# A change to a kernel

A Trainium2 kernel in Tile. Each change is traced through the code before it is run; then its result is given, and at the end why.

## The inputs

From the reference program:

~~~python
D_MODEL = 1024
BATCH = 1
SEQ = 256
DEPTH = 1
GLA_HEADS = 4
GLA_DK = D_MODEL // 2 // GLA_HEADS
GLA_DV = D_MODEL // GLA_HEADS
GLA_LOWRANK = 16
GLA_TAU = 16.0
GLA_CHUNK = 64
FNET_GROUPS = 4
FNET_GW = D_MODEL // 8
MEM_LEN = 256
MEM_HEADS = 4
MEM_HD = D_MODEL // 8
N_BRANCH = 3
N_EXPERTS = 32
TOP_K = 4
D_FF = D_MODEL
SWIGLU_LIMIT = 7.0
SWIGLU_ALPHA = 1.702
MOE_BLOCK = 256
LN_EPS = 1e-5
RMS_EPS = 1e-6
DN_ALPHA = (2.0 * DEPTH) ** 0.25
DN_BETA = (8.0 * DEPTH) ** -0.25
QK_W = GLA_HEADS * GLA_DK
V_W = GLA_HEADS * GLA_DV
R_W = V_W
FN_W = FNET_GROUPS * FNET_GW
MQ_W = MEM_HEADS * MEM_HD
GATE_W = N_BRANCH * D_MODEL
IN_SIZES = (QK_W, QK_W, V_W, R_W, GLA_LOWRANK, GLA_LOWRANK, FN_W, MQ_W, GATE_W)
IN_WIDTH = sum(IN_SIZES)
kernel_name = "hybrid_gla_fnet_memxattn_moe_encoder"
~~~

The reference program's inputs, by name, type and shape:

~~~text
x: float32 [1, 256, 1024]
mem: float32 [1, 256, 1024]
ln_in_g: float32 [1024]
ln_in_b: float32 [1024]
ln_mem_g: float32 [1024]
ln_mem_b: float32 [1024]
w_in: float32 [1, 1024, 7200]
b_in: float32 [1, 7200]
w_decay_f: float32 [1, 16, 512]
b_decay_f: float32 [1, 512]
w_decay_b: float32 [1, 16, 512]
b_decay_b: float32 [1, 512]
gla_norm_g: float32 [1, 256]
w_br_gla: float32 [1, 1024, 1024]
w_br_fnet: float32 [1, 512, 1024]
w_br_mem: float32 [1, 512, 1024]
w_mem_kv: float32 [1, 1024, 1024]
w_out: float32 [1, 1024, 1024]
b_out: float32 [1, 1024]
ln1_g: float32 [1, 1024]
ln1_b: float32 [1, 1024]
w_router: float32 [1, 1024, 32]
b_router: float32 [1, 32]
w_gu: float32 [1, 32, 1024, 2048]
b_gu: float32 [1, 32, 2048]
w_down: float32 [1, 32, 1024, 1024]
b_down: float32 [1, 32, 1024]
ln2_g: float32 [1, 1024]
ln2_b: float32 [1, 1024]
~~~

## The kernel

This version passes the check below. Parts that the changes do not touch are left out, as marked.

~~~python
import math
from contextlib import ExitStack
import numpy as np
import concourse.bass as bass
import concourse.tile as tile
from concourse import mybir
from concourse._compat import with_exitstack
F32 = mybir.dt.float32
F32R = mybir.dt.float32r
U32 = mybir.dt.uint32
AF = mybir.ActivationFunctionType
ALU = mybir.AluOpType
AX = mybir.AxisListType
PSUM = bass.MemoryType.PSUM
D = 1024
S = 256
H = 4
NE = 32
ALPHA = 2.0 ** 0.25
LN_EPS = 1e-5
RMS_EPS = 1e-6
QSCALE = 128.0 ** -0.5
def shape_constants():
# ... lines 24 to 27 left out
    before = (i[:, None] < i[None, :]) * 1.0
    ones = np.ones((128, 128))
    rows = np.tile(np.eye(NE), (4, 1))
# ... lines 31 to 39 left out
    pos = np.concatenate([cpos[0], cpos[1], spos[0], spos[1]], 1)
    return {"c_keep": keep.astype(np.float32), "c_mix": mix.astype(np.float32), "c_pos": pos.astype(np.float32)}
class Ctx:
    pass
class Rstd:
    def __init__(self, K, v, eps, n):
        sm = K.small
        self.K, self.n = K, n
        self.ve = sm.tile([128, 8], F32, name="ve", tag="sm")[:, :n]
        self.y = sm.tile([128, 8], F32, name="rsy", tag="sm")[:, :n]
        K.nc.vector.tensor_scalar(self.ve, v, eps, None, ALU.add)
        K.nc.gpsimd.tensor_tensor(self.y, self.ve, K.mhalf[:, :n], ALU.pow)
    def end(self):
        nc, ve, y = self.K.nc, self.ve, self.y
        t = self.K.small.tile([128, 8], F32, name="rst", tag="sm")[:, :self.n]
        if self.n == 1:
            nc.vector.scalar_tensor_tensor(t, y, ve, y, ALU.mult, ALU.mult)
        else:
            nc.vector.tensor_tensor(t, y, y, ALU.mult)
            nc.vector.tensor_tensor(t, t, ve, ALU.mult)
        nc.vector.tensor_scalar(t, t, -0.5, 1.5, ALU.mult, ALU.add)
        nc.vector.tensor_tensor(y, y, t, ALU.mult)
        return y
def rstd(K, v, eps, n):
    return Rstd(K, v, eps, n).end()
def ln_stats(K, x):
    nc, sm = K.nc, K.small
    st = sm.tile([128, 2, 6], F32, name="bst", tag="st")
    for j in range(2):
        nc.vector.bn_stats(st[:, j], x[:, j * 512:(j + 1) * 512])
    mv = sm.tile([128, 2], F32, name="bmv", tag="mv")
    nc.vector.bn_aggr(mv, st)
    return mv
def ln_apply(K, x, mv, r, g, b, out, cut=D):
    nc = K.nc
    if cut < D:
        c = slice(cut, D)
        t = K.small.tile([128, 8], F32, name="nmr", tag="sm")[:, 0:1]
        nc.vector.scalar_tensor_tensor(t, mv[:, 0:1], -1.0, r, ALU.mult, ALU.mult)
# ... lines 79 to 81 left out
    if cut:
        c = slice(0, cut)
        nc.vector.scalar_tensor_tensor(out[:, c], x[:, c], mv[:, 0:1], g[:, c], ALU.subtract, ALU.mult)
        nc.vector.scalar_tensor_tensor(out[:, c], out[:, c], r, b[:, c], ALU.mult, ALU.add)
def layer_norm(K, x, g, b, out):
    mv = ln_stats(K, x)
    ln_apply(K, x, mv, rstd(K, mv[:, 1:2], LN_EPS, 1), g, b, out, 768)
def split(K, src, hi, lo):
    K.nc.scalar.activation(hi, src, AF.Copy)
    K.nc.vector.tensor_tensor(lo, src, hi.bitcast(F32), ALU.subtract)
class Split:
    def __init__(self, hi, lo):
        self.hi, self.lo = hi, lo
    def at(self, k, sl=slice(0, S)):
        return self.hi[k // 4][:, k % 4, sl], self.lo[k // 4][:, k % 4, sl]
def transpose_split(K, x, tau, T, j):
    nc = K.nc
    ps = K.ps.tile([128, 4, 128], F32, name="tps", tag="ms")
    for c in range(4):
        nc.tensor.transpose(ps[:, c], x[:, (j * 4 + c) * 128:(j * 4 + c + 1) * 128], K.ident)
    sl = slice(tau * 128, tau * 128 + 128)
    split(K, ps, T.hi[j][:, :, sl], T.lo[j][:, :, sl])
def mm3(K, out, w, x, first, last):
    nc = K.nc
    (wh, wl), (xh, xl) = w, x
    nc.tensor.matmul(out, wh, xh, start=first, stop=False)
    nc.tensor.matmul(out, wh, xl, start=False, stop=False)
    nc.tensor.matmul(out, wl, xh, start=False, stop=last)
def load_w(K, W, c0, n, kn, eng=None):
    w = K.wraw.tile([128, 2048], F32, name="wraw", tag="wraw")[:, :kn * n].rearrange("p (k n) -> p k n", k=kn)
    (eng or K.nc.sync).dma_start(w, W[:, c0:c0 + n].rearrange("(k p) n -> p k n", p=128))
    return w
def split_w(K, w):
    m, n = w.shape[1:]
    parts = []
    for name in ("whi", "wlo"):
        t = K.wspl.tile([128, 1024], F32R, name=name, tag=name)[:, :m * n]
        parts.append(t.rearrange("p (m n) -> p m n", m=m))
    split(K, w, *parts)
    return parts
class Background:
    def __init__(self, wait):
        self.todo, self.debt = [], -wait
    def add(self, gen):
        self.todo.append(gen)
    def step(self):
        while self.todo:
            try:
                return next(self.todo[0])
            except StopIteration:
                self.todo.pop(0)
        return None
    def tick(self, us):
        self.debt = min(self.debt + us, 4.0)
        while self.debt > 0:
            c = self.step()
            if c is None:
                return
            self.debt -= c
    def finish(self, gen):
        while gen in self.todo:
            self.step()
@with_exitstack
def mixer(ctx: ExitStack, K, A):
    tc, nc = K.tc, K.nc
    pool = lambda name, bufs: ctx.enter_context(tc.tile_pool(name=name, bufs=bufs))
    P = {n: pool(n, bufs) for n, bufs in (("o", 4), ("wraw", 3), ("n", 2), ("m", 4), ("mone", 1), ("wspl", 4), ("g", 2))}
    K.pool, K.wraw, K.wspl, one = P, P["wraw"], P["wspl"], P["mone"]
    K.ps = ctx.enter_context(tc.tile_pool(name="mps", bufs=4, space=PSUM))
    bg = Background(K.WAIT)
    TICK = K.TICK
    def at(name, shape=(4, S), dt=F32, tag="m"):
        return K.pool[tag].tile([128, *shape], dt, name=name, tag="a")
    def split_tiles(name, n, tag):
        return Split(*[[at(f"{name}{part}{j}", dt=F32R, tag=tag) for j in range(n)] for part in "hl"])
    def late(ap, src):
        nc.sync.dma_start(ap, src)
    def load_bc(name, ap, tag):
        t = at(name, (D,), tag=tag)
        late(t, ap[None, :].broadcast_to([128, D]))
        return t
    w_in, b_in = A["w_in"][0], A["b_in"][0]
    hs = K.h1
    nc.scalar.preload_act_table_set("natural_log_exp_and_others")
    first = K.early.tile([128, 4, D], F32, name="first", tag="ring0")
# ... lines 167 to 174 left out
    cm = one.tile([128, 384], F32, name="cm")
    chan, amask = cm[:, 0:128], [cm[:, 128:256], cm[:, 256:384]]
    brow = one.tile([64, 128], F32, name="brow")
    bT = one.tile([128, 64], F32, name="bT")
    blr = one.tile([32, 1], F32, name="blr")
    lrT = one.tile([33, S], F32, name="lrT")
    nc.gpsimd.memset(brow, 0.0)
    nc.gpsimd.memset(lrT[32:33], 1.0)
    hTt = K.early.tile([128, 4, 4, S], F32R, name="hT", tag="ring3")
    hT = Split([hTt[:, 0], hTt[:, 1]], [hTt[:, 2], hTt[:, 3]])
    part = K.early.tile([128, 4, D], F32, name="parts", tag="ring2")
    part2 = K.early.tile([128, 4, D], F32, name="parts2", tag="ring4")
    part3 = K.early.tile([128, 4, D], F32, name="parts3", tag="ring5")
    def at_part(i, shape=(4, S), part=part):
        names = "abc"[:len(shape)]
        return part[:, i].rearrange(f"p ({' '.join(names)}) -> p {' '.join(names)}", **dict(zip(names[1:], shape[1:])))
    for ap, src in ((blr, b_in[3072:3104].rearrange("(p c) -> p c", c=1)),
                    (brow[0:24], b_in[0:3072].rearrange("(c p) -> c p", p=128)),
# ... lines 193 to 195 left out
        nc.scalar.dma_start(ap, src)
    half = [slice(0, 512), slice(512, 768), slice(768, D)]
    V, act, gp = nc.vector, nc.scalar, nc.gpsimd
    with tc.manual_schedule(engines={mybir.EngineType.DVE, mybir.EngineType.PE, mybir.EngineType.Activation}):
        idle = K.ps.tile([128, 128], F32, name="idle", tag="ms")
# ... lines 201 to 207 left out
        for tau, r in enumerate((r0, r1)):
            rs_[tau] = r.end()
            c = half[2]
            t = K.small.tile([128, 8], F32, name="nmr", tag="sm")[:, 0:1]
# ... lines 212 to 217 left out
        for tau in range(2):
            c = half[0]
            V.scalar_tensor_tensor(hs[tau][:, c], hs[tau][:, c], rs_[tau], b[:, c], ALU.mult, ALU.add)
        for tau in range(2):
# ... lines 222 to 231 left out
    gla = K.early.tile([128, 4, D], F32, name="gla", tag="ring0")
# ... lines 233 to 237 left out
    def project_T(W, c0, nch, X, kn, evac, first=None):
        m = 16 // kn
        for u in range(0, nch, m):
            wu = first[u // m] if first else load_w(K, W, c0 + u * 128, m * 128, kn)
            for pr in range(0, m, 2):
                w = wu[:, :, pr * 128:pr * 128 + 256]
                ps = K.ps.tile([128, 2, S], F32, name="pj", tag="pj")
# ... lines 245 to 251 left out
    def project_tok(W, c0, X, evac, last=False, eng=None):
        ws = [load_w(K, W, c0 + half * 256, 256, 8) for half in range(2)]
        ps = [K.ps.tile([128, 2, 256], F32, name="pj", tag="pj") for _ in range(2)]
        def run(tau, half, parts):
            sl = slice(tau * 128, tau * 128 + 128)
            for k in range(8):
                hi, lo = parts[k // 4]
                mm3(K, ps[tau][:, half], X.at(k, sl), (hi[:, k % 4], lo[:, k % 4]), k == 0, k == 7)
        allp = []
        for half in range(2):
            parts = [split_w(K, ws[half][:, i * 4:i * 4 + 4]) for i in range(2)]
            allp.append(parts)
            run(0, half, parts)
            bg.tick(TICK)
            if not last:
                run(1, half, parts)
                bg.tick(TICK)
        if last:
            K.order = tc.manual_schedule(engines={mybir.EngineType.DVE, mybir.EngineType.PE})
            K.order.__enter__()
        evac(0, ps[0].rearrange("p c n -> p (c n)"))
# ... lines 273 to 276 left out
    ps = K.ps.tile([128, 2, S], F32, name="pj", tag="pj")
# ... lines 278 to 281 left out
    psb = K.ps.tile([128, 64], F32, name="psb", tag="ms")
# ... lines 283 to 286 left out
    for tau in range(2):
# ... lines 288 to 291 left out
    def mem_norm_gen():
        ms = []
        for x in xm:
            ms.append(ln_stats(K, x))
            yield 1.4
        rs = [rstd(K, m[:, 1:2], LN_EPS, 1) for m in ms]
        yield 0.8
        for tau in range(2):
            ln_apply(K, xm[tau], ms[tau], rs[tau], gm, bm, xm[tau], 0)
            yield 0.1
    def mem_turn_gen():
        for tau in range(2):
            for j in range(2):
                transpose_split(K, xm[tau], tau, mT, j)
                yield 0.7
# ... lines 307 to 311 left out
    def decay_gen():
        for d in range(2):
            la = at_part(d, part=part3)
            for hp in range(2):
                ps = K.ps.tile([128, 2, S], F32, name="lps", tag="ms")
# ... lines 317 to 327 left out
                yield 0.7
            r = slice(None) if d == 0 else slice(None, None, -1)
            flat = la.rearrange("p h s -> p (h s)")
            cum[d] = at_part(d, (D,))
# ... lines 332 to 336 left out
    def ev_qk(c, ps):
        for j in range(2):
            cc = c + j
            if cc < 4:
                nc.vector.tensor_scalar(qT[:, cc], ps[:, j], bT[:, cc:cc + 1], QSCALE, ALU.add, ALU.mult)
            else:
                nc.scalar.activation(kT[:, cc - 4], ps[:, j], AF.Identity, bias=bT[:, cc:cc + 1])
    project_T(w_in, 0, 8, hT, 8, ev_qk, wq)
    qin, kin, cross = [None] * 2, [None] * 2, [None] * 2
    shift = None
    def gla_gen():
        for d in range(2):
            c3 = cum[d].rearrange("p (n c) -> p n c", c=128)
            c4 = cum[d].rearrange("p (h t c) -> p h t c", t=2, c=128)
            src, dst = (0, 1) if d == 0 else (1, 0)
            mid, end = (63, 127) if d == 0 else (64, 0)
            x = cross[d] = at(f"x{d}", (2, H, 128), tag="o")
            q4 = qT.rearrange("p h (t c) -> p h t c", t=2)
# ... lines 355 to 378 left out
    for u in range(2):
        sl = slice(u * 512, (u + 1) * 512)
        project_tok(w_in, 1024 + u * 512, hT,
                    lambda tau, ps: nc.vector.tensor_tensor(v[tau][:, sl], ps, bv[:, sl], ALU.add))
# ... lines 383 to 394 left out
    def ev_mk(c, ps):
        nc.vector.tensor_copy(mkT[:, c:c + 2], ps)
    def ev_id(dst, bcol):
        def ev(c, ps):
            for j in range(2):
                nc.scalar.activation(dst[:, c + j], ps[:, j], AF.Identity, bias=bT[:, bcol + c + j:bcol + c + j + 1])
        return ev
    project_T(w_in, 3616, 4, hT, 8, ev_id(mqT, 28))
    bg.finish(memg)
    project_T(A["w_mem_kv"][0], 0, 4, mT, 8, ev_mk)
    pT = [None, None]
    def attn_gen():
        for m in range(2):
            pT[m] = at(f"pT{m}", (H, S), tag="m")
        for tau in range(2):
            p = at_part(2 + tau, (H, 256))
            nm = K.small.tile([128, 8], F32, name="nm", tag="sm")
            sm = K.small.tile([128, 8], F32, name="smx", tag="sm")
            for hp in range(2):
                ps = K.ps.tile([128, 2, 256], F32, name="scps", tag="ms")
# ... lines 415 to 428 left out
            for m in range(2):
                ps = K.ps.tile([128, H, 128], F32, name="ptps", tag="ms")
# ... lines 431 to 439 left out
    project_T(w_in, 3104, 4, hT, 8, ev_id(fnT, 24))
    bg.finish(attng)
    os_ = [None, None]
    small = K.early.tile([128, 4, 4, S], F32R, name="small", tag="ring4")
    omT, yfT = [Split([small[:, i]], [small[:, i + 1]]) for i in (0, 2)]
    def inner_gen():
        att, attx = [], []
        for tau in range(2):
            sl = slice(tau * 128, tau * 128 + 128)
            both = at_part(tau, (2, H, 128))
            for d in range(2):
                ps = K.ps.tile([128, H, 128], F32, name="aps", tag="ms")
# ... lines 452 to 461 left out
        for d in range(2):
            ps = K.ps.tile([128, H, 128], F32, name="xps", tag="ms")
# ... lines 464 to 468 left out
        for tau in range(2):
            o = os_[tau] = at_part(tau, (H, 256))
            ss = K.small.tile([128, 8], F32, name="oss", tag="sm")[:, :H]
            for hp in range(2):
                ps = K.ps.tile([128, 2, 256], F32, name="ops", tag="ms")
                for j in range(2):
                    hh = hp * 2 + j
                    vs = slice(hh * 256, (hh + 1) * 256)
                    nc.tensor.matmul(ps[:, j], att[tau][:, hh], v[tau][:, vs], start=True, stop=False)
                    nc.tensor.matmul(ps[:, j], attx[1 - tau][:, hh], v[1 - tau][:, vs], start=False, stop=True)
                nc.scalar.activation(o[:, hp * 2:hp * 2 + 2], ps, AF.Copy)
                for j in range(2):
                    hh = hp * 2 + j
                    junk = one.tile([128, 256], F32, name="junk", tag="junk", bufs=1)
# ... lines 483 to 487 left out
    def om_gen():
        for hp in range(2):
            ps = K.ps.tile([128, 2, S], F32, name="omps", tag="ms")
            for j in range(2):
                hh = hp * 2 + j
                for m in range(2):
                    nc.tensor.matmul(ps[:, j], mv[:, m, hh * 128:hh * 128 + 128], pT[m][:, hh],
                                     start=m == 0, stop=m == 1)
            split(K, ps, omT.hi[0][:, hp * 2:hp * 2 + 2], omT.lo[0][:, hp * 2:hp * 2 + 2])
            yield 0.7
    def fnet_gen():
# ... lines 499 to 503 left out
        for tau in range(2):
            ps = K.ps.tile([128, 4, 128], F32, name="cdps", tag="ms")
# ... lines 506 to 515 left out
        for gp in range(2):
            ps = K.ps.tile([128, 2, S], F32, name="pdps", tag="ms")
            for j in range(2):
                for half, table, sl, to in ((0, cpos, slice(0, 129), slice(0, 129)), (1, spos, slice(1, 128), slice(129, S))):
                    for tau in range(2):
                        nc.tensor.matmul(ps[:, j, to], ab[tau][:, gp * 2 + j, half * 128:half * 128 + 128],
# ... lines 522 to 530 left out
    def residual_gen():
        bo = at_part(1, (D,), part3)
        late(bo, A["b_out"].broadcast_to([128, D]))
        for tau in range(2):
            nc.scalar.activation(hs[tau], hs[tau], AF.Copy, scale=ALPHA)
            nc.gpsimd.tensor_tensor(hs[tau], hs[tau], bo, ALU.add)
            yield 0
# ... lines 538 to 541 left out
    def ev_r(c, ps):
        dst = rs[c // 4]
        for j in range(2):
            cc = 16 + c + j
            nc.scalar.activation(dst[:, (c + j) % 4], ps[:, j], AF.Sigmoid, bias=bT[:, cc:cc + 1])
        for j in range(2):
            cc = 16 + c + j
            s = dst[:, (c + j) % 4]
            nc.vector.scalar_tensor_tensor(s, ps[:, j], bT[:, cc:cc + 1], s, ALU.add, ALU.mult)
    bg.finish(glag)
    project_T(w_in, 2048, 8, hT, 8, ev_r)
    oT = split_tiles("oT", 2, "o")
    def ot_gen():
        for tau in range(2):
            for j in range(2):
                ps = K.ps.tile([128, 4, 128], F32, name="otps", tag="ms")
                of = os_[tau].rearrange("p h v -> p (h v)")
                for c in range(4):
                    cc = j * 4 + c
                    nc.tensor.transpose(ps[:, c], of[:, cc * 128:cc * 128 + 128], K.ident)
                sl = slice(tau * 128, tau * 128 + 128)
                t = at("ot", (4, 128), tag="m")
                for c in range(2):
# ... lines 565 to 571 left out
    for bi in (1, 2, 0):
        if bi == 1:
            K.early_load(1)
        if bi == 2:
            bg.finish(resg)
            K.early_load(0)
        if bi == 0:
            K.early_load(5)
        gt = gates[bi] = []
        tiles = [at(f"gt{bi}{j}", tag="mn"[bi]) for j in range(2)] if bi != 2 else None
        def ev_g(c, ps):
            gt.append(tiles[c // 4][:, c % 4:c % 4 + 2] if tiles else K.ps.tile([128, 2, S], F32, name="gt2", tag="ms"))
            for j in range(2):
                cc = 32 + bi * 8 + c + j
                nc.scalar.activation(gt[c // 2][:, j], ps[:, j], AF.Sigmoid, bias=bT[:, cc:cc + 1])
        project_T(w_in, 4128 + bi * 1024, 8, hT, 8, ev_g)
    bg.finish(otg)
    K.early_load(2)
    mgT = [None, None]
    merged = gates[1]
    for bi, name, X, kn, gen in ((1, "w_br_fnet", yfT, 4, fnetg), (2, "w_br_mem", omT, 4, omg),
                                 (0, "w_br_gla", oT, 8, otg)):
        bg.finish(gen)
        def ev_y(c, ps):
            j = c // 4
# ... lines 597 to 611 left out
    st = [K.small.tile([128, 2, 6], F32, name=f"st{t}", tag="st") for t in range(2)]
    class Merged:
        @staticmethod
        def at(k, sl):
            return mgT[k // 4].at(k % 4, sl)
    for u in range(2):
        sl = slice(u * 512, (u + 1) * 512)
        if u == 0:
            K.early_load(4)
        def ev_o(tau, ps):
            nc.vector.tensor_tensor(hs[tau][:, sl], hs[tau][:, sl], ps, ALU.add)
            nc.vector.bn_stats(st[tau][:, u], hs[tau][:, sl])
            if u == 1:
                mv_ = K.small.tile([128, 2], F32, name="bmv", tag="mv")
                nc.vector.bn_aggr(mv_, st[tau])
                r = Rstd(K, mv_[:, 1:2], LN_EPS, 1)
                nc.vector.scalar_tensor_tensor(hs[tau], hs[tau], mv_[:, 0:1], g1, ALU.subtract, ALU.mult)
                nc.vector.scalar_tensor_tensor(hs[tau], hs[tau], r.end(), b1, ALU.mult, ALU.add)
        project_tok(A["w_out"][0], u * 512, Merged, ev_o, last=u == 1)
def new_unit(K, shape):
    i = K.slot_no % K.NRING
    K.slot_no += 1
    return (K.early if i in K.EARLY else K.ring[i]).tile([128, *shape], F32, name="wexp", tag=f"ring{i}")
def load_gu(K, A, p, i, w=None):
    if (p, i) in K.loaded:
        return K.loaded[p, i]
    w = K.loaded[p, i] = w or new_unit(K, (2, 2 * D))
    src = A["w_gu"][0, 2 * p + i % 2, i // 2 * 256:i // 2 * 256 + 256].rearrange("(p k) n -> p k n", p=128)
    K.tc.keep_in_program_order(K.nc.sync.dma_start(w, src))
    return w
def load_down(K, A, p, i):
    w = new_unit(K, (4, D))
    K.nc.sync.dma_start(w, A["w_down"][0, 2 * p + i % 2, i // 2 * 512:i // 2 * 512 + 512].rearrange(
        "(p k) n -> p k n", p=128))
    return w
def swiglu(nc, g, s, out, gate, up):
    nc.vector.tensor_scalar(g, gate, 7.0, None, ALU.min)
    nc.scalar.activation(s, g, AF.Sigmoid, scale=1.702)
    nc.vector.tensor_scalar(out, up, 7.0, -7.0, ALU.min, ALU.max)
    nc.vector.tensor_tensor(g, g, s, ALU.mult)
    nc.vector.scalar_tensor_tensor(out, out, 1.0, g, ALU.add, ALU.mult)
@with_exitstack
def moe(ctx, K, A):
    tc, nc = K.tc, K.nc
    h1 = K.h1
    K.ring = {i: ctx.enter_context(tc.tile_pool(name=f"ring{i}", bufs=1, reuse_waits="tile")) for i in (6, 8, 7, 9)}
    big = ctx.enter_context(tc.tile_pool(name="mbig", bufs=2, reuse_waits="tile"))
    one = ctx.enter_context(tc.tile_pool(name="mone", bufs=1, reuse_waits="tile"))
    ps = ctx.enter_context(tc.tile_pool(name="eps", bufs=2, space=PSUM, reuse_waits="tile"))
    gps = lambda: ps.tile([128, 512], F32, name="gps", tag="g", bufs=4)
    yps = lambda: ps.tile([128, 512], F32, name="yps", tag="y", bufs=2)
    mps = lambda: ps.tile([128, 512], F32, name="mps", tag="m", bufs=2)
    bias, wr, br = K.bias, K.wr, K.br
    mask = one.tile([128, 2, NE], F32, name="mask")
    wts, slot, sm = K.wts, K.slot, K.small
    iota = K.iota[:, :NE]
    top = []
    shp = [128, 2, 2, 64]
    def onehot(p, tau, P):
        sh = [128, 2, 64]
        nc.vector.tensor_tensor(P[:, tau], K.iota1[:, None, :].broadcast_to(sh),
                                slot[:, tau, 2 * p:2 * p + 2, None].broadcast_to(sh), ALU.is_equal)
    def pick(p, tau, P, t, j, last, first):
        for c in range(4):
            f0 = j * 512 + c // 2 * 256
            nc.tensor.matmul(t[:, c], h1[tau][:, f0 + c % 2:f0 + 256:2],
                             P[:, tau].rearrange("p e s -> p (e s)"), start=first and c == 0, stop=last,
                             skip_group_check=True)
    def new_P():
        return big.tile([128, 2, 2, 64], F32, name="P", tag="P", bufs=2)
    P0 = new_P()
    t0 = [mps().rearrange("p (c n) -> p c n", c=4) for _ in range(2)]
    hrT, lgs = [None, None], [None, None]
    def turn(tau):
        hrT[tau] = big.tile([128, 8, 128], F32, name="hrT", tag="xT")
        for j in range(2):
            t = yps().rearrange("p (c n) -> p c n", c=4)
            for c in range(4):
                nc.tensor.transpose(t[:, c], h1[tau][:, j * 4 + c::8], K.ident)
            nc.scalar.activation(hrT[tau][:, j * 4:j * 4 + 4], t, AF.Copy)
    def score(tau, ks):
        if not ks.start:
            lgs[tau] = gps()[:, :NE]
        for k in range(ks.start, ks.stop):
            nc.tensor.matmul(lgs[tau], hrT[tau][:, k], wr[:, k], start=k == 0, stop=k == 7)
    def choose(tau):
        lg = one.tile([128, NE], F32, name=f"lg{tau}")
        nc.vector.tensor_tensor(lg, lgs[tau], br, ALU.add)
        mx = one.tile([128, 8], F32, name=f"mx{tau}")
        ix = sm.tile([128, 8], U32, name="ix", tag="sm")
        xf = sm.tile([128, 8], F32, name="xf", tag="sm")
        nc.vector.max(mx, lg)
        nc.vector.max_index(ix, mx, lg)
        nc.vector.tensor_copy(xf, ix)
        eq = big.tile([128, NE, 4], F32, name="eq", tag="sel", bufs=2)
        nc.vector.tensor_tensor(eq, iota[:, :, None].broadcast_to([128, NE, 4]),
                                xf[:, None, :4].broadcast_to([128, NE, 4]), ALU.is_equal)
        nc.vector.reduce_sum(mask[:, tau], eq, AX.X)
        top.append((mx, eq))
    def place(tau):
        pp = gps()[:, :NE]
        if tau:
            nc.tensor.matmul(pp, K.ones, mask[:, 0], start=True, stop=False)
        nc.tensor.matmul(pp, K.before, mask[:, tau], start=tau == 0, stop=True)
        nc.vector.scalar_tensor_tensor(slot[:, tau], pp, 1.0, mask[:, tau], ALU.add, ALU.mult)
        onehot(0, tau, P0)
    idle = gps()[:, :128]
    def spin(n, out=None):
        for _ in range(n):
            ins = nc.tensor.matmul(idle if out is None else out, K.ident, K.ident, start=True, stop=True)
            if out is not None:
                tc.keep_in_program_order(ins)
    spin(2)
    turn(0)
    spin(2)
    score(0, slice(0, 8))
    spin(6)
    turn(1)
    spin(2)
    choose(0)
    score(1, slice(0, 4))
    place(0)
    score(1, slice(4, 8))
    choose(1)
    for j in range(2):
        pick(0, 0, P0, t0[j], j, False, True)
    place(1)
    for j in range(2):
        pick(0, 1, P0, t0[j], j, True, False)
    K.order.__exit__(None, None, None)
    def gather(p):
        if p:
            P = new_P()
            for tau in range(2):
                onehot(p, tau, P)
        else:
            P = P0
        xT = big.tile([128, 8, 128], F32, name="xT", tag="xT")
        for j in range(2):
            t = mps().rearrange("p (c n) -> p c n", c=4) if p else t0[j]
            for tau in range(2):
                if p:
                    pick(p, tau, P, t, j, tau == 1, tau == 0)
            nc.scalar.activation(xT[:, j * 4:j * 4 + 4], t, AF.Copy)
        return xT, P
    def weigh(p, P):
        t = gps()
        for tau in range(2):
            nc.tensor.transpose(t[:, tau * 128:tau * 128 + 128], P[:, tau].rearrange("p e s -> p (e s)"), K.ident)
        G = big.tile([128, S], F32R, name="G", tag="G", bufs=2)
        nc.scalar.activation(G, t[:, :S], AF.Copy)
        t = gps()
        for tau in range(2):
            nc.tensor.matmul(t[:, 0:2], P[:, tau].rearrange("p e s -> p (e s)"), wts[:, tau, 2 * p:2 * p + 2],
                             start=tau == 0, stop=tau == 1)
        w = big.tile([128, 1], F32, name="sw", tag="sw", bufs=2)
        for e in range(2):
            nc.scalar.activation(w[e * 64:e * 64 + 64], t[e * 64:e * 64 + 64, e:e + 1], AF.Copy)
        return G, w
    for p, k in [(p, k) for p in range(2) for k in range(8)][:K.NRING + 2]:
        if (p, k) not in ((0, 7), (1, 2)):
            load_gu(K, A, p, k)
    K.loaded[0, 7] = [big.tile([128, 2 * D], F32, name="wexp", tag=tag, bufs=1) for tag in ("work", "y")]
    for k, w in enumerate(K.loaded[0, 7]):
        nc.sync.dma_start(w, A["w_gu"][0, 1, 768:1024].rearrange("(p k) n -> p k n", p=128)[:, k])
    load_gu(K, A, 1, 2, K.res.tile([128, 2, 2 * D], F32, name="wexp", tag="sum", bufs=1))
    xT, P = gather(0)
    z = K.z = [None, None]
    for tau, (mx, eq) in enumerate(top):
        nm = sm.tile([128, 8], F32, name="nmx", tag="sm")
        nc.vector.tensor_scalar(nm[:, 0:1], mx[:, 0:1], -1.0, None, ALU.mult)
        ex = sm.tile([128, 8], F32, name="ex", tag="sm")
        su = sm.tile([128, 8], F32, name="su", tag="sm")
        nc.scalar.activation(ex[:, :4], mx[:, :4], AF.Exp, bias=nm[:, 0:1], accum_out=su[:, 0:1])
        nc.vector.reciprocal(su[:, 0:1], su[:, 0:1])
        nc.vector.tensor_scalar(ex[:, :4], ex[:, :4], su[:, 0:1], None, ALU.mult)
        nc.vector.tensor_tensor(eq, eq, ex[:, None, :4].broadcast_to([128, NE, 4]), ALU.mult)
        nc.vector.reduce_sum(wts[:, tau], eq, AX.X)
    cp = gps()[:1, :NE]
    for tau in range(2):
        nc.tensor.matmul(cp, K.ones[:, 0:1], mask[:, tau], start=tau == 0, stop=tau == 1)
    cm = sm.tile([128, 8], F32, name="cm", tag="sm")
    ci = one.tile([1, 1], mybir.dt.int32, name="ci")
    nc.vector.reduce_max(cm[:1, 0:1], cp, AX.X)
    nc.vector.tensor_copy(ci, cm[:1, 0:1])
    GU_ROWS = [(n * 32, 0) for n in range(4)]
    DN_ROWS = [(n * 32, 512) for n in range(2)]
    def add_bias(acc, p, at, first):
        t = big.tile([128, 2, 64], F32, name="sel", tag="sel", bufs=2)
        nc.gpsimd.tensor_copy(t, K.rows[:, 2 * p:2 * p + 2, None].broadcast_to([128, 2, 64]))
        for ac, (r0, c0) in zip(acc, at):
            r = slice(r0, r0 + 32)
            nc.tensor.matmul(ac, t[r].rearrange("k e s -> k (e s)"), bias[r, c0:c0 + ac.shape[-1]], start=first,
                             stop=not first, skip_group_check=True)
    def pair_mm(acc, xT, k, w, first, last):
        for e in range(2):
            nc.tensor.matmul(acc[e * 64:e * 64 + 64], xT[:, k, e * 64:e * 64 + 64], w[e], start=first, stop=last,
                             skip_group_check=True)
    def up(p, xT):
        g = [gps() for _ in range(4)]
        early = p > 0
        if early:
            add_bias(g, p, GU_ROWS, True)
        for k in range(8):
            if k % 2 == 0:
                ws = [load_gu(K, A, p, k + e) for e in range(2)]
            for n in range(4):
                cols = slice(n * 512, n * 512 + 512)
                pair_mm(g[n], xT, k, [w[k % 2][:, cols] if isinstance(w, list) else w[:, k % 2, cols] for w in ws],
                        not early and k == 0, early and k == 7)
        if not early:
            add_bias(g, p, GU_ROWS, False)
        if p == 0:
            K.work = big.tile([128, 2, D], F32, name="work", tag="work", bufs=1)
        a = K.work[:, 0]
        t = big.tile([128, 4, 512], F32, name="sg", tag="y", bufs=1)
        for i in range(2):
            swiglu(nc, t[:, i], t[:, 2 + i], a[:, i * 512:i * 512 + 512], g[i], g[2 + i])
        return a
    def transpose_act(p, a, last):
        aT = K.work[:, 1].rearrange("p (k n) -> p k n", k=8)
        for j in range(2):
            t = gps().rearrange("p (c n) -> p c n", c=4)
            for c in range(4):
                nc.tensor.transpose(t[:, c], a[:, j * 4 + c::8] if last else a[:, j * 512 + c:j * 512 + 512:4], K.ident)
            nc.scalar.activation(aT[:, j * 4:j * 4 + 4], t, AF.Copy)
        return aT
    def leave(y, acc, w, sl):
        nc.scalar.activation(y[:, 0, sl], acc, AF.Copy, scale=w)
        nc.vector.scalar_tensor_tensor(y[:, 1, sl], acc, w, y[:, 0, sl].bitcast(F32), ALU.mult, ALU.subtract)
    def new_y():
        return big.tile([128, 2, D], F32R, name="y", tag="y", bufs=1)
    def down(p, aT, w):
        yy = [yps() for _ in range(2)]
        add_bias(yy, p, DN_ROWS, True)
        for i in range(2):
            ws = [load_down(K, A, p, i * 2 + e) for e in range(2)]
            for k in range(4):
                for n in range(2):
                    pair_mm(yy[n], aT, i * 4 + k, [x[:, k, n * 512:n * 512 + 512] for x in ws], False, i * 4 + k == 7)
                if p == NE // 2 - 2 and i * 4 + k in (1, 3, 5):
                    spin(2, mps()[:, :128])
        y = new_y()
        for n in range(2):
            leave(y, yy[n], w, slice(n * 512, n * 512 + 512))
        return y
    def combine(y, G, sl, first=False, psum=None):
        for tau in range(2):
            c = (psum or mps)()[:, :sl.stop - sl.start]
            for i in range(2):
                nc.tensor.matmul(c, G[:, tau * 128:tau * 128 + 128], y[:, i, sl], start=i == 0, stop=i == 1)
            if first:
                nc.vector.scalar_tensor_tensor(z[tau][:, sl], h1[tau][:, sl], ALPHA, c, ALU.mult, ALU.add)
            else:
                nc.vector.tensor_tensor(z[tau][:, sl], z[tau][:, sl], c, ALU.add)
    def last_parts(p):
        parts = ((slice(0, 512), gps(), (0, 4, 8)), (slice(512, 768), gps()[:, :256], (0, 8)),
                 (slice(768, 1024), gps()[:, :256], (0, 4, 8)))
        add_bias([ps for _, ps, _ in parts], p, [(0, 512), (32, 512), (32, 768)], True)
        return parts
    def last_down(p, aT, G, sw, parts):
        src = [A["w_down"][0, 2 * p + e].rearrange("(p k) n -> p k n", p=128) for e in range(2)]
        y = new_y()
        st = one.tile([128, 2, 4, 6], F32, name="st2")
        for sl, ps, ks in parts:
            for k0, k1 in zip(ks, ks[1:]):
                w = new_unit(K, (2, k1 - k0, sl.stop - sl.start))
                for e in range(2):
                    nc.sync.dma_start(w[:, e], src[e][:, k0:k1, sl])
                for k in range(k0, k1):
                    pair_mm(ps, aT, k, [w[:, e, k - k0] for e in range(2)], False, k == 7)
            leave(y, ps, sw, sl)
            combine(y, G, sl)
            for c in range(sl.start // 256, sl.stop // 256):
                for tau in range(2):
                    nc.vector.bn_stats(st[:, tau, c], z[tau][:, c * 256:c * 256 + 256])
        return st
    def norm_rows(gb):
        t = big.tile([128, 2, 128], F32, name="nsel", tag="P", bufs=2)
        nc.gpsimd.tensor_copy(t, K.rows[:, 0:2, None].broadcast_to([128, 2, 128]))
        for r0, o in zip((64, 96), gb):
            for n in range(2):
                ps = mps()
                nc.tensor.matmul(ps, t[r0:r0 + 2, n], bias[r0:r0 + 2, 512:1024], start=True, stop=True)
                nc.scalar.activation(o[:, n * 512:n * 512 + 512], ps, AF.Copy)
    held = None
    for p in range(NE // 2):
        a = up(p, xT)
        if p == 1:
            t = K.res.tile([128, 4, D], F32, name="sum", tag="sum", bufs=1)
            z[:], gb = (t[:, 0], t[:, 1]), (t[:, 2], t[:, 3])
        if held:
            y = down(p - 1, held[0], held[2])
        nxt = gather(p + 1) if p + 1 < NE // 2 else (None, None)
        aT = transpose_act(p, a, p == NE // 2 - 1)
        if p == NE // 4:
            norm_rows(gb)
        G, w = weigh(p, P)
        if p == NE // 2 - 1:
            parts = last_parts(p)
        if held:
            for n in range(2):
                combine(y, held[1], slice(n * 512, n * 512 + 512), p == 1, (yps, mps)[n])
        held = (aT, G, w)
        xT, P = nxt
    finish(K, A, [K.work[:, 0], K.work[:, 1]], last_down(p, *held, parts), *gb)
    K.many = nc.values_load(ci, min_val=0, max_val=256)
@with_exitstack
def overflow(ctx, K, A):
    tc, nc, h1, z, slot, wts = K.tc, K.nc, K.h1, K.z, K.slot, K.wts
    one = ctx.enter_context(tc.tile_pool(name="oone", bufs=1))
    sb = ctx.enter_context(tc.tile_pool(name="osb", bufs=2))
    ps = ctx.enter_context(tc.tile_pool(name="ops", bufs=2, space=PSUM))
    NS = 192
    parts = ((0, 128), (128, 64))
    bias = one.tile([NE, 3 * D], F32, name="obias")
    nc.sync.dma_start(bias[:, 0:2 * D], A["b_gu"][0])
    nc.sync.dma_start(bias[:, 2 * D:], A["b_down"][0])
    ctr = one.tile([128, 1], F32, name="ctr")
    nc.vector.memset(ctr, 0.0)
    with tc.For_i(0, NE, 1) as e:
        oh = sb.tile([128, NE], F32, name="oh")
        nc.vector.tensor_scalar(oh, K.iota[:, :NE], ctr, None, ALU.is_equal)
        col = sb.tile([128, 2, 2], F32, name="col")
        for i, t in enumerate((slot, wts)):
            tmp = sb.tile([128, 2, NE], F32, name="tmp")
            nc.vector.tensor_tensor(tmp, t, oh[:, None, :].broadcast_to([128, 2, NE]), ALU.mult)
            nc.vector.reduce_sum(col[:, i], tmp, AX.X)
        eq = sb.tile([NE, 1], F32, name="eq")
        er = sb.tile([NE, 128], F32, name="er")
        nc.vector.tensor_scalar(eq, K.pidx[:NE], ctr[:NE], None, ALU.is_equal)
        nc.vector.tensor_scalar(er, K.ones[:NE], eq, None, ALU.mult)
        nc.vector.tensor_scalar(ctr, ctr, 1.0, None, ALU.add)
        P = sb.tile([128, 2, NS], F32, name="oP")
        W = sb.tile([128, 2, NS], F32, name="oW")
        cs = sb.tile([128, 3, 2], F32, name="cs")
        for g in range(3):
            nc.vector.tensor_scalar(cs[:, g], col[:, 0], -64.0 * (g + 1), None, ALU.add)
        for tau in range(2):
            for g in range(3):
                nc.vector.tensor_scalar(P[:, tau, g * 64:g * 64 + 64], K.iota1, cs[:, g, tau:tau + 1], None,
                                        ALU.is_equal)
            nc.vector.tensor_scalar(W[:, tau], P[:, tau], col[:, 1, tau:tau + 1], None, ALU.mult)
        xT = sb.tile([128, 8, NS], F32, name="oxT")
        for c in range(8):
            t = ps.tile([128, 512], F32, name="ot", tag="t")
            for tau in range(2):
                nc.tensor.matmul(t[:, :NS], h1[tau][:, c::8], P[:, tau], start=tau == 0, stop=tau == 1)
            nc.scalar.activation(xT[:, c], t[:, :NS], AF.Copy)
        G = sb.tile([128, 2, S], F32, name="oG")
        for i, (s0, n) in enumerate(parts):
            t = ps.tile([128, 512], F32, name="ot", tag="t")
            for tau in range(2):
                nc.tensor.transpose(t[:n, tau * 128:tau * 128 + 128], W[:, tau, s0:s0 + n], K.ident)
            nc.scalar.activation(G[:n, i], t[:n, :S], AF.Copy)
        act = sb.tile([128, 2, D], F32, name="oact", bufs=1)
        wg = A["w_gu"][0, e].rearrange("(p k) (j n) -> p k j n", p=128, j=2)
        wd = A["w_down"][0, e].rearrange("(p k) n -> p k n", p=128)
        for hf in range(2):
            cols = slice(hf * 512, hf * 512 + 512)
            acc = [[ps.tile([128, 512], F32, name="oacc", tag="acc", bufs=4) for j in range(2)] for _ in parts]
            for i, (s0, n) in enumerate(parts):
                for j in range(2):
                    nc.tensor.matmul(acc[i][j][:n], er[:, :n], bias[:, j * D + hf * 512:j * D + hf * 512 + 512],
                                     start=True, stop=False)
            for k in range(8):
                w = sb.tile([128, 2, 512], F32, name="ow", tag="ow", bufs=4)
                nc.sync.dma_start(w, wg[:, k, :, cols])
                for i, (s0, n) in enumerate(parts):
                    for j in range(2):
                        nc.tensor.matmul(acc[i][j][:n], xT[:, k, s0:s0 + n], w[:, j], start=False, stop=k == 7)
            for i, (s0, n) in enumerate(parts):
                g = sb.tile([128, 512], F32, name="og")
                s = sb.tile([128, 512], F32, name="os")
                swiglu(nc, g[:n], s[:n], act[:n, i, cols], acc[i][0][:n], acc[i][1][:n])
        aT = sb.tile([128, 8, NS], F32, name="oaT", bufs=1)
        for c in range(8):
            t = ps.tile([128, 512], F32, name="ot", tag="t")
            for i, (s0, n) in enumerate(parts):
                nc.tensor.transpose(t[:, s0:s0 + n], act[:n, i, c::8], K.ident[:n, :n])
            nc.scalar.activation(aT[:, c], t[:, :NS], AF.Copy)
        for hf in range(2):
            cols = slice(hf * 512, hf * 512 + 512)
            acc = [ps.tile([128, 512], F32, name="oacc", tag="acc", bufs=4) for _ in parts]
            for i, (s0, n) in enumerate(parts):
                nc.tensor.matmul(acc[i][:n], er[:, :n], bias[:, 2 * D + hf * 512:2 * D + hf * 512 + 512],
                                 start=True, stop=False)
            for k in range(8):
                w = sb.tile([128, 2, 512], F32, name="ow", tag="ow", bufs=4)
                nc.sync.dma_start(w[:, 0], wd[:, k, cols])
                for i, (s0, n) in enumerate(parts):
                    nc.tensor.matmul(acc[i][:n], aT[:, k, s0:s0 + n], w[:, 0], start=False, stop=k == 7)
            y = sb.tile([128, 2, 512], F32, name="oy")
            for i, (s0, n) in enumerate(parts):
                nc.scalar.activation(y[:n, i], acc[i][:n], AF.Copy)
            for tau in range(2):
                t = ps.tile([128, 512], F32, name="ot", tag="t")
                for i, (s0, n) in enumerate(parts):
                    nc.tensor.matmul(t, G[:n, i, tau * 128:tau * 128 + 128], y[:n, i], start=i == 0, stop=i == 1)
                nc.vector.tensor_tensor(z[tau][:, cols], z[tau][:, cols], t, ALU.add)
def finish(K, A, o, st, g, b):
    nc, z, sm = K.nc, K.z, K.small
    with K.tc.manual_schedule(engines={mybir.EngineType.DVE}):
        mv = sm.tile([128, 2, 2], F32, name="mv2", tag="sm4", bufs=2)
        for tau in range(2):
            nc.vector.bn_aggr(mv[:, tau], st[:, tau])
        m = mv[:, :, 0]
        r = Rstd(K, mv[:, :, 1], LN_EPS, 2)
        for tau in range(2):
            nc.vector.scalar_tensor_tensor(o[tau], z[tau], m[:, tau:tau + 1], g, ALU.subtract, ALU.mult)
        r = r.end()
        for tau in range(2):
            nc.vector.scalar_tensor_tensor(o[tau], o[tau], r[:, tau:tau + 1], b, ALU.mult, ALU.add)
            nc.sync.dma_start(A["out"][0, tau * 128:tau * 128 + 128], o[tau])
def block(tc, A):
    nc = tc.nc
    K = Ctx()
    K.tc, K.nc = tc, nc
    K.TICK, K.WAIT = 1.05, 0.0
    with tc.tile_pool(name="cst", bufs=1) as c, tc.tile_pool(name="small", bufs=8) as sm, \
            tc.tile_pool(name="early", bufs=1, reuse_waits="tile") as early:
        K.small = sm
        kp = c.tile([128, A["c_keep"].shape[1]], F32, name="kp")
        K.kp = kp
        K.ident, K.before, K.ones, K.iota = kp[:, :128], kp[:, 128:256], kp[:, 256:384], kp[:, 384:449]
        K.pidx, K.CAP = kp[:, 449:450], 64
        K.iota1 = K.iota[:, 1:65]
        K.rows = kp[:, 450:482]
        K.bias = c.tile([128, D], F32, name="ebias")
        K.mhalf = c.tile([128, 8], F32, name='mh')
        nc.gpsimd.memset(K.mhalf, -0.5)
        K.h1 = [c.tile([128, D], F32, name=f'h1{t}') for t in range(2)]
        K.wr = c.tile([128, 8, NE], F32, name="wr")
        K.br = c.tile([128, NE], F32, name="br")
        K.early = early
        K.EARLY, K.NRING, K.slot_no, K.loaded = (0, 1, 2, 3, 4, 5), 10, 0, {}
        def early_load(e):
            w = early.tile([128, 2, 2 * D], F32, name="wexp", tag=f"ring{e}")
            load_gu(K, A, 0, e, w)
            K.slot_no += 1
        K.early_load = early_load
        mixer(K, A)
        with tc.tile_pool(name="res", bufs=1, side="right", reuse_waits="tile") as c:
            K.wts = c.tile([128, 2, NE], F32, name="wts")
            K.slot = c.tile([128, 2, NE], F32, name="slot")
            K.res = c
            moe(K, A)
            with tc.If(K.many > K.CAP):
                overflow(K, A)
                with tc.tile_pool(name="fin", bufs=1) as pool:
                    st = pool.tile([128, 2, 4, 6], F32, name="st3")
                    gb = []
                    for name in ("ln2_g", "ln2_b"):
                        gb.append(pool.tile([128, D], F32, name=name))
                        nc.sync.dma_start(gb[-1], A[name].broadcast_to([128, D]))
                    for tau in range(2):
                        for q in range(4):
                            nc.vector.bn_stats(st[:, tau, q], K.z[tau][:, q * 256:q * 256 + 256])
                    finish(K, A, [pool.tile([128, D], F32, name=f"o2{t}") for t in range(2)], st, *gb)
_INS = ["x", "mem", "ln_in_g", "ln_in_b", "ln_mem_g", "ln_mem_b", "w_in", "b_in", "w_decay_f", "b_decay_f",
        "w_decay_b", "b_decay_b", "gla_norm_g", "w_br_gla", "w_br_fnet", "w_br_mem", "w_mem_kv", "w_out", "b_out",
        "ln1_g", "ln1_b", "w_router", "b_router", "w_gu", "b_gu", "w_down", "b_down", "ln2_g", "ln2_b"]
def kernel(**inputs):
# ... lines 1075 to 1079 left out
    arrays, A = {}, {}
    for name, a in data.items():
        arrays[f"in_{name}_dram"] = a
        A[name] = nc.dram_tensor(f"in_{name}_dram", a.shape, mybir.dt.from_np(a.dtype), kind="ExternalInput").ap()
    A["out"] = nc.dram_tensor("out_0_dram", (1, S, D), F32, kind="ExternalOutput").ap()
    with tile.TileContext(nc) as tc:
        block(tc, A)
    r = run_bass_kernel_spmd(nc, [arrays], core_ids=[0])
    return r.results[0]["out_0_dram"]
~~~

## The check

Each version is built for the chip and then run in the instruction-level simulator with its race detector on. The run must end, and the outputs must be finite and agree with the reference within bounds. A version can fail by a data race, a semaphore race, a deadlock, NaN or inf, wrong values, a read of memory that it has not written, or a refusal by the build. The simulator fills memory that was never written with NaN and refuses most reads of bytes that still belong to an earlier tile. Tile gives a tile its slot at its first write; tiles of one tag take their slots in the order in which the code first writes them, while other ready work may be reordered; a deadlock over slots is found when the kernel is built.

## Change 1, to the kernel above

~~~diff
--- before.py
+++ after.py
@@ -739,13 +739,12 @@
     for j in range(2):
         pick(0, 1, P0, t0[j], j, True, False)
     K.order.__exit__(None, None, None)
-    def gather(p):
-        if p:
-            P = new_P()
-            for tau in range(2):
-                onehot(p, tau, P)
-        else:
-            P = P0
+    def choice(p):
+        P = new_P()
+        for tau in range(2):
+            onehot(p, tau, P)
+        return P
+    def gather(p, P):
         xT = big.tile([128, 8, 128], F32, name="xT", tag="xT")
         for j in range(2):
             t = mps().rearrange("p (c n) -> p c n", c=4) if p else t0[j]
@@ -753,7 +752,7 @@
                 if p:
                     pick(p, tau, P, t, j, tau == 1, tau == 0)
             nc.scalar.activation(xT[:, j * 4:j * 4 + 4], t, AF.Copy)
-        return xT, P
+        return xT
     def weigh(p, P):
         t = gps()
         for tau in range(2):
@@ -775,7 +774,7 @@
     for k, w in enumerate(K.loaded[0, 7]):
         nc.sync.dma_start(w, A["w_gu"][0, 1, 768:1024].rearrange("(p k) n -> p k n", p=128)[:, k])
     load_gu(K, A, 1, 2, K.res.tile([128, 2, 2 * D], F32, name="wexp", tag="sum", bufs=1))
-    xT, P = gather(0)
+    xT, P = gather(0, P0), P0
     z = K.z = [None, None]
     for tau, (mx, eq) in enumerate(top):
         nm = sm.tile([128, 8], F32, name="nmx", tag="sm")
@@ -895,26 +894,31 @@
                 nc.tensor.matmul(ps, t[r0:r0 + 2, n], bias[r0:r0 + 2, 512:1024], start=True, stop=True)
                 nc.scalar.activation(o[:, n * 512:n * 512 + 512], ps, AF.Copy)
     held = None
-    for p in range(NE // 2):
-        a = up(p, xT)
-        if p == 1:
-            t = K.res.tile([128, 4, D], F32, name="sum", tag="sum", bufs=1)
-            z[:], gb = (t[:, 0], t[:, 1]), (t[:, 2], t[:, 3])
-        if held:
-            y = down(p - 1, held[0], held[2])
-        nxt = gather(p + 1) if p + 1 < NE // 2 else (None, None)
-        aT = transpose_act(p, a, p == NE // 2 - 1)
-        if p == NE // 4:
-            norm_rows(gb)
-        G, w = weigh(p, P)
-        if p == NE // 2 - 1:
-            parts = last_parts(p)
-        if held:
-            for n in range(2):
-                combine(y, held[1], slice(n * 512, n * 512 + 512), p == 1, (yps, mps)[n])
-        held = (aT, G, w)
-        xT, P = nxt
-    finish(K, A, [K.work[:, 0], K.work[:, 1]], last_down(p, *held, parts), *gb)
+    with tc.manual_schedule(engines={mybir.EngineType.DVE, mybir.EngineType.PE, mybir.EngineType.Activation}):
+        for p in range(NE // 2):
+            a = up(p, xT)
+            if p == 1:
+                t = K.res.tile([128, 4, D], F32, name="sum", tag="sum", bufs=1)
+                z[:], gb = (t[:, 0], t[:, 1]), (t[:, 2], t[:, 3])
+            more = p + 1 < NE // 2
+            if more:
+                P1 = choice(p + 1)
+            if held:
+                y = down(p - 1, held[0], held[2])
+            if more:
+                xT = gather(p + 1, P1)
+            aT = transpose_act(p, a, p == NE // 2 - 1)
+            if p == NE // 4:
+                norm_rows(gb)
+            G, w = weigh(p, P)
+            if p == NE // 2 - 1:
+                parts = last_parts(p)
+            if held:
+                for n in range(2):
+                    combine(y, held[1], slice(n * 512, n * 512 + 512), p == 1, (yps, mps)[n])
+            held = (aT, G, w)
+            P = P1
+        finish(K, A, [K.work[:, 0], K.work[:, 1]], last_down(p, *held, parts), *gb)
     K.many = nc.values_load(ci, min_val=0, max_val=256)
 @with_exitstack
 def overflow(ctx, K, A):
~~~

### Trace

1. The diff, in order.
 - `gather(p)` is cut in two. `choice(p)` makes the tile of tag "P" (`bufs=2`) and writes it by `onehot` on VectorE. `gather(p, P)` keeps the picks into `mps` tiles (tag "m", 2 banks), and the ACT copies into `xT`.
 - The call before the loop becomes `xT, P = gather(0, P0), P0`.
 - The loop and `finish` go under `tc.manual_schedule` for DVE, PE and Activation, so those three engines follow program order.
 - `choice(p + 1)` now stands before `down(p - 1, ...)`, and the picks of `gather(p + 1, P1)` stay after it.
 - `P = P1` replaces `xT, P = nxt`.

2. Names and values. On trip 0 `P` is P0 and `xT` is that of pair 0. `up(0, xT)` reads it before `xT = gather(1, P1)` rebinds the name, and `weigh(0, P)` reads P0. On trip 15 `more` is false, `P1` is still pair 15's tile and `P = P1` has no reader afterwards; `weigh(15, P)` uses the value set at the end of trip 14, which is `choice(15)`. No later code reads the stale `xT`. The names carry the right pairs.

3. `choice` early, tag "P". Trip 0: P0 has one slot, P1 takes the other. Trip 1: `choice(2)` needs P0's slot, whose last reader is `weigh(0, P)` on trip 0, earlier in PE order. Trip 7: `choice(8)` needs P6's slot, last read in `weigh(6)`. Trip 14: `choice(15)` needs P13's, last read in `weigh(13)`. The regular rotation holds, since `weigh(p-1)` precedes `choice(p+1)` everywhere.

4. Gate, up and down accumulators under fixed order. `up` takes four `gps` tiles (tag "g", 4 banks), and `swiglu` reads them before the two of `transpose_act` and the two of `weigh`. `down` takes both `yps` banks, `leave` reads both, and `combine(..., (yps, mps)[n])` comes after. Gather's two `mps` tiles are each copied by ACT right after their picks. For trip 15, `last_parts` takes three `gps` tiles after `weigh` has released its own. Each bank's previous readers stand earlier in program order, so no cycle appears here.

5. Tag "y", one slot, and "work". The order is `K.loaded[0, 7]`, then "sg" in `up(0)`, "sg" in `up(1)`, `y` of `down(0)`, "sg" in `up(2)`. The weights in "work" and "y" are last read by the k=6 and the k=7 matmuls of `up(0)`, before `swiglu` writes. `y` of trip p is read by `combine` on the same trip, before the next `up`. `K.work[:, 1]` is read by `down(p - 1)` before `transpose_act(p)` overwrites it. These orders agree.

6. Tags "G", "sw", "xT", "sum". On trip p, G(p) needs the slot of G(p-2), read last by `combine` on trip p-1. w(p) needs that of w(p-2), read by `down(p-2)` on trip p-1. xT(p+1) needs that of xT(p-1), read in `up(p-1)`. Tag "sum" holds unit (1, 2), which `up(1)` reads before the first `combine` writes z into the replacement. Nothing waits on something later.

7. Tag "P" has one more user: `norm_rows`, run at `p == NE // 4`, that is p = 8. It holds `t = big.tile([128, 2, 128], F32, name="nsel", tag="P", bufs=2)` and `nc.gpsimd.tensor_copy(t, ...)`. Which tiles own the two slots at that point? Trip 8 by hand:
 - `up(8)`.
 - `choice(9)` writes P9 in the slot that P7 left.
 - `down(7)`, then `gather(9, P9)`.
 - `transpose_act(8)`.
 - `norm_rows(gb)`: nsel asks for a slot.
 - `weigh(8, P8)`: PE transposes and matmuls read P8.
 P8 is not finished until `weigh(8)`, and P9 is not finished until `weigh(9)` on trip 9. Both slots are therefore owned, and the older one is freed only by PE instructions of `weigh(8)`.

8. Could nsel still get its slot? Its first write is on GpSimd, which the manual schedule does not name, so GpSimd could hold it back until P8 is free. Its readers, though, are `nc.tensor.matmul(ps, t[r0:r0 + 2, n], ...)`, four of them on PE, and in program order they precede `nc.tensor.transpose(t[...], P[:, tau]...)` and the `wts` matmuls of `weigh(8)`. PE is in the new block's engine set. The cycle closes:
 - the `norm_rows` matmuls wait for the nsel copy;
 - the copy waits for P8's slot;
 - that slot waits for `weigh(8)` on PE;
 - `weigh(8)` stands behind the `norm_rows` matmuls on PE.

9. Why was the old version free of this? There `gather(9)` also made P9 before `norm_rows`, with `weigh(8)` after, so the slots were just as full. PE was not held to program order after `K.order.__exit__`, so the ready transposes and matmuls of `weigh(8)` could be scheduled ahead of the `norm_rows` matmuls, freeing P8. That freedom is exactly what the `with` line removes. A swap of slot order gives no relief: nsel is first written after P9 and before P10, and P9's own last reader comes later still.

10. Does any escape lie in the ACT or DVE streams? The `norm_rows` ACT copies into gb come after its matmuls and only lengthen the wait. The `mps` tiles it takes are free after the copies of `gather(9)`. Neither affects P8. The "P" tiles are plain `big.tile` allocations with `bufs=2`, so there is no third slot.

11. Remaining places. Tag "sel" holds the two "eq" tiles, read last by DVE before the loop, then the bias selectors, consumed in PE order. Ring slots are refilled by sync DMAs in the same order in which `up` and `down` read them. `finish` opens a second `manual_schedule` for DVE inside the first; the printed lines do not show how the builder treats nesting, so no verdict rests on it. New operands are unchanged in kind and memory, and no space is added. Of the partly left out functions, none decides the cycle of step 8.

12. Weighing: values, names and the regular rotations hold. The cycle at p = 8 is met on every schedule, because fixed PE order and the two-slot tag both force it. A deadlock over slots is found as the kernel is built, ahead of any simulated run. The forecast is that the build stops on trip 8, waiting for a slot of tag "P" for nsel.

Verdict before the run: it deadlocks (chance of passing: 4 in 100).

### Result

The version deadlocked.

~~~text
DeadlockException: Deadlock detected!
Tile sel_5742 (needed by I-5743, InstTensorCopy from kernel.py::800) is waiting for a slot of tag 'sel' (without tag= or offset=, a tile's tag is its name) of pool 'mbig' (bufs=2); all of that tag's slots are held by sel_5527, sel_5629.
Tile nsel_5482 (needed by I-5483, InstTensorCopy from kernel.py::890) is waiting for a slot of tag 'P' of pool 'mbig' (bufs=2); all of that tag's slots are held by P_5180, P_5395.
Tile wexp_5653 (needed by I-5654, InstDMACopy from kernel.py::644) is waiting for a slot of tag 'ring2' of pool 'early' (bufs=1); all of that tag's slots are held by wexp_5533.
Tile wexp_5655 (needed by I-5656, InstDMACopy from kernel.py::644) is waiting for a slot of tag 'ring3' of pool 'early' (bufs=1); all of that tag's slots are held by wexp_5535.
If the tiles on a line above must be live at the same time, raise bufs= for their tag or give some of them another tag.
  line 1089, in kernel: with tile.TileContext(nc) as tc:
~~~

## Trying a fix

Steps 7 and 8 found this fault: `nsel_5482` waits for tag 'P', held by `P_5180` (pair 8) and `P_5395` (pair 9). The `sel` and ring lines name later trips' tiles, stalled behind it. `weigh(8, P)` must precede `norm_rows(gb)` on PE, freeing pair 8's slot.

~~~diff
--- before.py
+++ after.py
@@ -909,7 +909,7 @@
                 xT = gather(p + 1, P1)
             aT = transpose_act(p, a, p == NE // 2 - 1)
+            G, w = weigh(p, P)
             if p == NE // 4:
                 norm_rows(gb)
-            G, w = weigh(p, P)
             if p == NE // 2 - 1:
                 parts = last_parts(p)
~~~

After `weigh(8, P)` pair 8's slot is free for nsel. `choice(10)` then takes nsel's slot, whose matmuls stand on trip 8, and `choice(11)` takes pair 9's after `weigh(9, P)`. The `mps` banks are copied out by ACT in order before `combine` asks for one. No space is added. The remaining risk is a second cycle on trip 15 or in the nested schedule of `finish`; the printed orders show none, so passing is likely. Chance of passing: 87 in 100.

The patched version passed the check.

The run confirms that reading pair 8's tile before `norm_rows(gb)` lets the build finish and the outputs agree; the patched version was not run on a chip. It says nothing of other orders. The patch cures the fault. It keeps the manual schedule and the early `choice(p + 1)`, and gives up only the place of `norm_rows` ahead of `weigh(8, P)`, for its matmuls on PE and its copies on ACT.

## Why change 1 failed

Where a tile that asks for a slot of a full tag and the tiles that hold the slots are read on one engine kept in program order, the last readers there of some held tile must stand ahead of the new tile's own readers. The rule comes from the code, that is `bufs=2` and the engine set. The kernel before the change had the same call order, but PE was unordered in the loop, so `weigh(8, P)` could go first.

On a chip. The build stops while the instructions are being ordered, so no program exists and nothing reaches a chip.

The trace in hindsight. Steps 7 and 8 decide the case, and they hold. Step 9's account of why the earlier kernel escaped is an inference from the freed PE order, and it fits the pass of that kernel. Step 11 left the nested `manual_schedule` in `finish` open; the patched version keeps that nesting and passes, which settles that it is accepted. The trace did not predict the `sel` and `wexp` lines. They likely follow from the stalled PE stream, and the pass of the patched version fits that.

To carry over. When a change puts an engine under a manual schedule, list every user of each tag, including rare ones such as a call made on a single trip. For each, check that the last readers of the slot it needs stand before its own readers in that engine's program order.
